# A change to a kernel

A Trainium2 kernel in raw Bass. Each change is traced through the code before it is run; then its result is given, and at the end why.

## The inputs

From the reference program:

~~~python
D_MODEL = 1024
BATCH = 1
SEQ = 512
DEPTH = 2
POOL_GROUPS = 4
POOL_WINDOWS = (2, 4, 8, 16)
POOL_WIDTH = 3 * D_MODEL // 8
POOL_GROUP_DIM = POOL_WIDTH // POOL_GROUPS
CONV_WIDTH = 3 * D_MODEL // 8
HEAD_DIM = 64
DIL_CONFIGS = ((128, 1), (512, 4), (2048, 16))
HEADS_PER_GROUP = 4
ATTN_HEADS = HEADS_PER_GROUP * len(DIL_CONFIGS)
ATTN_WIDTH = ATTN_HEADS * HEAD_DIM
ATTN_OUT_WIDTH = HEADS_PER_GROUP * HEAD_DIM
ROT_DIM = HEAD_DIM // 4
ROPE_THETA = 500000.0
QUERY_BLOCK = 128
N_BRANCHES = 3
IN_SPLITS = (POOL_WIDTH, CONV_WIDTH, CONV_WIDTH, CONV_WIDTH, ATTN_WIDTH, ATTN_WIDTH, ATTN_WIDTH, N_BRANCHES * D_MODEL)
IN_WIDTH = POOL_WIDTH + 3 * CONV_WIDTH + 3 * ATTN_WIDTH + N_BRANCHES * D_MODEL
MEM_LEN = 256
MEM_HEADS = 4
MEM_HEAD_DIM = D_MODEL // 8
MEM_WIDTH = MEM_HEADS * MEM_HEAD_DIM
D_FF = ((8 * D_MODEL // 3 + 127) // 128) * 128
CONV_K = 3
RMS_EPS = 1e-6
GRID_W = 64
CTX_LEN = 256
ROPE_THETA_2 = 10000.0
ROPE_FREQS = HEAD_DIM // 4
A_HEADS = 8
def setup_inputs(seed=0):
    out = dict(first_inputs(seed))
    for name, value in second_inputs(seed + 1).items():
        if name != "x":
            out[name + "_2"] = value
    return out
def setup_inputs(seed=0):
    import zlib
    import numpy as np
    out = dict(_drawn_inputs(seed))
    spreads = {}
    factors = {'b_mod_2': 2.853,
     'norm_g_2': 4.641,
     'qk_norm_a_2': 8.0,
     'diff_lambda_2': 5.485,
     'diff_subln_2': 8.0,
     'sink_c_2': 8.0,
     'rpb_d_2': 8.0}
    for name, (base, spread) in spreads.items():
        noise = np.random.default_rng([zlib.crc32(name.encode()), seed]).standard_normal(out[name].shape)
        drawn = base * np.exp(spread * noise) if base else spread * noise
        out[name] = __import__('jax').numpy.asarray(drawn.astype(out[name].dtype))
    for name, factor in factors.items():
        out[name] = (out[name] * factor).astype(out[name].dtype)
    return out
~~~

## The kernel

This version passes the check below. Parts that the changes do not touch are left out, as marked.

~~~python
from contextlib import ExitStack, contextmanager
import concourse.bass as bass
from concourse import mybir
ALU = mybir.AluOpType
ACT = mybir.ActivationFunctionType
AX = mybir.AxisListType
F32 = mybir.dt.float32
F32R = mybir.dt.float32r
I32 = mybir.dt.int32
P = 128
DEPTH = 2
D = 1024
KB = D // P
# ... lines 14 to 19 left out
HEADS = 4
QKV = 6
MIX_IN = 4 * POOL + 3 * QKV
FF = 2816 // P
DOWN_UNITS = -(-FF // KB)
C_BX, C_BB, C_BC, C_Q, C_K, C_V = POOL, 2 * POOL, 3 * POOL, 4 * POOL, 4 * POOL + QKV, 4 * POOL + 2 * QKV
G_MIX, G_MIXP, G_MEM, G_MEMP, G_KV, G_FFN, G_FFNP = (KB * i for i in range(7))
# ... lines 27 to 50 left out
BIAS_HEADS = 2 * HEADS
STAGED_AT = 13
LAG = 4
RAW_SLOTS = 4
SLOTS = 2
# ... lines 56 to 59 left out
    def at(self, name, more=0):
        return self.n[name] + more + self.var[name]
    def add(self, name, k=1):
        self.n[name] += k
# ... lines 64 to 75 left out
def build(nc, stream, modw, crow, x, mem, params1, positions, consts, poolw, masks, ctx, params2, small2, rope2, band, rpb, out):
    with ExitStack() as stack:
# ... lines 78 to 89 left out
        RAW = place("RAW", [P, RAW_SLOTS, D])
        WH = place("WH", [P, SLOTS, D], F32R)
        WL = place("WL", [P, SLOTS, D], F32R)
# ... lines 93 to 114 left out
        Z = top[0]
        HHI = place("HHI", [P, KB, T], F32R, at=Z)
        HLO = place("HLO", [P, KB, T], F32R, at=Z + KB * T)
# ... lines 118 to 150 left out
        VM = place("VM", [P, 2, HEADS * P], at=ZB + KB * TC)
        QM = place("QM", [P, HEADS, T], at=ZB + KB * TC + 2 * HEADS * P)
# ... lines 153 to 156 left out
        OMHI = place("OMHI", [P, HEADS, T], F32R, at=ZU)
        OMLO = place("OMLO", [P, HEADS, T], F32R, at=ZU + HEADS * T)
# ... lines 159 to 213 left out
        def third_home(name, at):
            return tuple(place(f"{name}_{part}", [P, D], F32R, at=at + j * D) for j, part in enumerate(("HIGH", "LOW")))
# ... lines 216 to 339 left out
        landed = [sem(f"landed{s}") for s in range(RAW_SLOTS)]
        high_split, split_ready, units_done = sem("high_split"), sem("split_ready"), sem("units_done")
# ... lines 342 to 355 left out
        mem_ready, layer_ready = sem("mem_ready"), sem("layer_ready")
        merge_done, gate_taken, ab_taken = sem("merge_done"), sem("gate_taken"), sem("ab_taken")
        conv_ready, silu_ready = sem("conv_ready"), sem("silu_ready")
        rows_in, in2, ctx_in = sem("rows_in"), sem("in2"), sem("ctx_in")
        modw_in = [sem(f"modw_in{s}") for s in range(2)]
        crow_in, crow_ready, mod_used = sem("crow_in"), sem("crow_ready"), sem("mod_used")
        lam_ready, y_squared = sem("lam_ready"), sem("y_squared")
        relu_ready, root_row, hsq_ready = sem("relu_ready"), sem("root_row"), sem("hsq_ready")
        qk_high, qk_staged, v_high, v_staged = sem("qk_high"), sem("qk_staged"), sem("v_high"), sem("v_staged")
        sq_summed = sem("sq_summed")
        y_zero = sem("y_zero")
        probs_summed, probs_inverse = sem("probs_summed"), sem("probs_inverse")
        of_taken, head_sum, head_normed, mr_ready = sem("of_taken"), sem("head_sum"), sem("head_normed"), sem("mr_ready")
        r_ready, scaled, combined, ptl_ready = sem("r_ready"), sem("scaled"), sem("combined"), sem("ptl_ready")
        full_scores, full_max, full_exp, full_inverse = sem("full_scores"), sem("full_max"), sem("full_exp"), sem("full_inverse")
        full_diag, full_turned, full_high, full_low = sem("full_diag"), sem("full_turned"), sem("full_high"), sem("full_low")
        full_values, full_out, full_out_low = sem("full_values"), sem("full_out"), sem("full_out_low")
        full_spread, full_norm, full_combined = sem("full_spread"), sem("full_norm"), sem("full_combined")
        full_kept, full_kept_low, full_first = sem("full_kept"), sem("full_kept_low"), sem("full_first")
        sub_stat, sub_logs, sub_root = sem("sub_stat"), sem("sub_logs"), sem("sub_root")
        sub_val, sub_high, sub_low = sem("sub_val"), sem("sub_high"), sem("sub_low")
        pair_scores, pair_max, pair_exp, pair_inverse = sem("pair_scores"), sem("pair_max"), sem("pair_exp"), sem("pair_inverse")
        pair_diag, pair_turned, pair_copied = sem("pair_diag"), sem("pair_turned"), sem("pair_copied")
        pair_spread, pair_norm = sem("pair_spread"), sem("pair_norm")
        pair_values, pair_out, pair_out_low = sem("pair_values"), sem("pair_out"), sem("pair_out_low")
        kept_high, kept_low, first_low = sem("kept_high"), sem("kept_low"), sem("first_low")
        grid_in, grid_ready = sem("grid_in"), sem("grid_ready")
        RAW_LAPS = tuple(f"lap{s}" for s in range(RAW_SLOTS))
        MARKS = ("sum", "of", "qkh", "qks", "vh", "vs", "r", "sc", "comb", "ptl", "modw0", "modw1", "crow", "modu", "relu", "y", "hsq", "bias", "in2", "units", "use0", "use1", "consts", "mem", "pool", "x", "sq", "sqt", "stat", "root", "val", "hi", "lo", "pooled", "mixed",
                 "vt", "vtr", "roped", "s", "max", "exp", "pt", "pts", "merge", "gate", "ab", "conv", "silu", "otd", "inverse", "sums", "w") + RAW_LAPS
        block = stack.enter_context(nc.Block())
        n_units = DEPTH * UNITS_1 + DEPTH * UNITS_2
        QUAD = {name: 1 for name in RAW_LAPS} | {"w": RAW_SLOTS}
        @block.sync
        def _(sp):
            sp.dma_start(ONES[:], consts[:, P:2 * P]).then_inc(ones_in, 16)
            sp.dma_start(COL[:], consts[:, 2 * P:2 * P + 16]).then_inc(ones_in, 16)
            for j in range(4):
                sp.dma_start(X[:, 2 * j:2 * j + 2, :], x[:, 2 * j:2 * j + 2, :]).then_inc(x_part[j], 16)
            sp.dma_start(PAR[:], params1).then_inc(par_in, 16)
            for s in range(RAW_SLOTS):
                sp.dma_start(RAW[:, s, :], stream[s, :, :]).then_inc(landed[s], 16)
            sp.dma_start(SIN[:].bitcast(I32), positions.partition_broadcast(P)).then_inc(consts_in, 16)
            sp.dma_start(IDENT[:], consts[:, 0:P]).then_inc(consts_in, 16)
            sp.dma_start(INV16[:].rearrange("p a b -> p (a b)"), consts[:, 2 * P + 16:2 * P + 64]).then_inc(consts_in, 16)
            sp.dma_start(MASK0[:], masks[:, 0:T + 3]).then_inc(consts_in, 16)
            sp.dma_start(MASK12[:], masks[:, T + 3:T + 3 + 2 * P]).then_inc(consts_in, 16)
            sp.dma_start(MEM[:], mem).then_inc(mem_in, 16)
            def stream_in(first, last):
                with sp.Fori(first, last) as i:
                    for s in range(RAW_SLOTS):
                        sp.wait_ge(split_ready, i * RAW_SLOTS + (s + 1 - RAW_SLOTS))
                        sp.dma_start(RAW[:, s:s + 1, :], stream[bass.ds(i * RAW_SLOTS + s, 1), :, :].rearrange("u p n -> p u n")).then_inc(landed[s], 16)
            stream_in(1, n_units // RAW_SLOTS)
            for u in range(n_units // RAW_SLOTS * RAW_SLOTS, n_units + SPLIT_AHEAD):
                sp.wait_ge(split_ready, u + 1 - RAW_SLOTS)
                sp.dma_start(RAW[:, u % RAW_SLOTS, :], stream[u, :, :]).then_inc(landed[u % RAW_SLOTS], 16)
            result = out.rearrange("(k p) t -> p k t", p=P)
            pieces = ((0, 2), (2, 4), (4, 6), (6, 7), (7, 8))
            for k0, k1 in pieces:
                sp.wait_ge(x_ready, DEPTH * 3 * KB + DEPTH * 2 * KB - KB + k1)
                sp.dma_start(result[:, k0:k1, :], X[:, k0:k1, :]).then_inc(stored, 16)
            sp.wait_ge(stored, 16 * len(pieces))
        @block.gpsimd
        def _(pool):
            for l in range(DEPTH):
                before_up = (l + 1) * UNITS_1 - DOWN_UNITS * KB - 2 * FF
                if l:
                    pool.wait_ge(mod_used, l * MOD_LAYER)
                pool.wait_ge(units_done, before_up - 2 * HEADS - KB)
                for v in range(2):
                    pool.dma_start(CROW[v][:], crow[v * D:(v + 1) * D].partition_broadcast(P)).then_inc(crow_in, 16)
                pool.wait_ge(units_done, before_up + 1)
                for u in range(MOD_LAYER):
                    if u >= 2:
                        pool.wait_ge(mod_used, l * MOD_LAYER + u - 1)
                    pool.dma_start(MODW[u % 2][:], modw[l * MOD_LAYER + u, :, :]).then_inc(modw_in[u % 2], 16)
            def keep_low(dst, src, hi, n):
                pool.wait_ge(kept_high, n)
                nc.gpsimd.tensor_tensor(dst, src, hi.bitcast(F32), ALU.subtract).then_inc(kept_low, 1)
            def grid_bias(j):
                pool.wait_ge(grid_in, 64 * (j + 1))
                for h in range(2):
                    b = GRID_BIAS[j % 2][h].rearrange("p (d c) -> p d c", c=HD)
                    nc.gpsimd.tensor_tensor(b, b, CMASK[:].unsqueeze(1).to_broadcast([P, DR, HD]), ALU.add).then_inc(grid_ready, 1)
            def full_keep_low(what, j):
                held, c = keep_of(what, j)
                pool.wait_ge(full_kept, KEEPS.index((what, j)) + 1)
                nc.gpsimd.tensor_tensor(U2R[:, c, :], U2[:, c, :], held.bitcast(F32), ALU.subtract).then_inc(full_kept_low, 1)
            def full_output(k):
                j, qb = k // FULL_QB, k % FULL_QB
                q = slice(qb * P, (qb + 1) * P)
                pool.wait_ge(full_out, k + 1)
                nc.gpsimd.tensor_copy(H2HI[:, j, q], FULL_O[:, k % 2, :])
                pool.drain()
                nc.gpsimd.tensor_tensor(H2LO[:, j, q], FULL_O[:, k % 2, :], H2HI[:, j, q].bitcast(F32), ALU.subtract).then_inc(full_out_low, 1)
            for k in range(FULL_PAIRS + 2):
                if k < FULL_PAIRS:
                    if 2 <= k < 26:
                        pool.wait_ge(full_spread, k - 1)
                    if k >= 26:
                        pool.wait_ge(full_turned, TURNED_FROM[k - 2][0] + 1)
                    for h in range(2 if plain(k) else 1):
                        pool.wait_ge(full_inverse, 2 * k + h + 1)
                        r = MX[:, 4 + 2 * (k % 2) + h:5 + 2 * (k % 2) + h]
                        nc.gpsimd.tensor_scalar(FULL_DIAG[:, k % 2, h, :], IDENT[:], r, None, ALU.mult).then_inc(full_diag, 1)
                if k >= 2 and plain(k - 2):
                    full_output(k - 2)
                for what in "qk":
                    if (k - 1, what) in KEEP_AT:
                        full_keep_low(*KEEP_AT[k - 1, what])
            def zero_outputs(l):
                pool.wait_ge(x_ready, KB * (DEPTH * 3 + 2 * l + 1))
                nc.gpsimd.memset(Y2[:], 0.0).then_inc(y_zero, 1)
            zero_outputs(0)
            def pair_output(k):
                c = k % 4 * P
                hi, lo = H2HI[:, k // 4, c:c + P], H2LO[:, k // 4, c:c + P]
                pool.wait_ge(pair_out, k + 1)
                nc.gpsimd.tensor_copy(hi, PAIR_O[:, k % 2, :])
                pool.drain()
                nc.gpsimd.tensor_tensor(lo, PAIR_O[:, k % 2, :], hi.bitcast(F32), ALU.subtract).then_inc(pair_out_low, 1)
            kept = 2
            for k in range(PAIRS):
                j, qb = k // 4, k % 4
                for h in range(2):
                    pool.wait_ge(pair_inverse, 2 * k + h + 1)
                    nc.gpsimd.tensor_scalar(PAIR_DIAG[:, k % 2, h, :], IDENT[:], pair_inverse_of(k, h), None, ALU.mult).then_inc(pair_diag, 1)
                if k >= 2:
                    pair_output(k - 2)
                if j < 7 and qb == 1:
                    kept += 1
                    keep_low(U2R[:, Q_CHUNK[j + 1], :], U2[:, Q_CHUNK[j + 1], :], PAIR_QH[j + 1], kept)
                if 3 <= j < 7 and qb == 2:
                    kept += 1
                    keep_low(U2R[:, K_CHUNK[j + 1], :], U2[:, K_CHUNK[j + 1], :], PAIR_KH[j + 1], kept)
                if k == 2:
                    grid_bias(0)
                if 4 <= j < 7 and qb == 2:
                    grid_bias(j - 3)
            for k in (PAIRS - 2, PAIRS - 1):
                pair_output(k)
            zero_outputs(1)
        @block.tensor
        def _(pe):
            m = Marks(*MARKS)
            def products(out, slot, b, hi, lo, start, stop):
                nc.tensor.matmul(out, WH[:, slot, b * P:(b + 1) * P], hi, start=start, stop=False)
                nc.tensor.matmul(out, WH[:, slot, b * P:(b + 1) * P], lo, start=False, stop=False)
                return nc.tensor.matmul(out, WL[:, slot, b * P:(b + 1) * P], hi, start=False, stop=stop)
            def unit_in():
                pe.wait_ge(split_ready, m.at("units", 1))
                return m.n["units"] % SLOTS
# ... lines 509 to 536 left out
            def chunk_pair(hi, lo, lag=LAG):
                slots = [(m.n["units"] + x) % SLOTS for x in range(2)]
                keep_clock(16)
                pe.wait_ge(split_ready, m.at("units", 2))
                for slot in slots:
                    set_in(slot)
                for k in range(KB + lag):
                    if k < KB:
                        m.add("lo")
                        pe.wait_ge(lo_ready, m.at("lo"))
                        last = products(bank(3 * slots[0]), slots[0], k, hi[:, k, :], lo[:, k, :], k == 0, k == KB - 1)
                        if k == KB - 1:
                            unit_out(last)
                    if k >= lag:
                        last = products(bank(3 * slots[1]), slots[1], k - lag, hi[:, k - lag, :], lo[:, k - lag, :], k == lag, k == KB + lag - 1)
                unit_out(last)
            def keep_clock(count):
                for _ in range(count):
# ... lines 555 to 581 left out
            for l in range(DEPTH):
                chunk_pair(HHI, HLO, 1)
                if l == 0:
                    memory_sums()
                chunk_third(HHI, HLO, THIRD_MIX)
                chunk(HHI, HLO)
                with m.loop(pe, (C_V - 4) // 2, units=2, use0=1, use1=1):
                    chunk(HHI, HLO)
                    chunk(HHI, HLO)
# ... lines 591 to 607 left out
                for c in range(QKV):
# ... lines 609 to 612 left out
                    chunk(HHI, HLO)
# ... lines 614 to 650 left out
                def gate_unit(bk, before=0, halfway=None):
# ... lines 652 to 655 left out
                    for k in range(KB):
                        if k == KB // 2 and halfway is not None:
                            halfway()
                        last = products(bank(bk), slot, k, HHI[:, k, :], HLO[:, k, :], k == 0, k == KB - 1)
# ... lines 660 to 678 left out
                            last = products(bank(bk), slot, 2 * c + k, BHI[:, 2 * POOL + k, :], BLO[:, 2 * POOL + k, :], k == 0, k == 1)
                    unit_out(last)
                for q in range(3 * KB):
                    if q == 0:
                        m.add("lo", 2 * POOL)
                        pe.wait_ge(lo_ready, m.at("lo"))
                    if q == 1:
                        sets_idle()
                        m.add("roped", 2 * QKV)
                        pe.wait_ge(roped, m.at("roped"))
                    if q == 0:
                        v_transposed(3)
                    if q == 1:
                        v_transposed(4)
                        v_transposed(5)
                        m.add("vtr", 4)
                        pe.wait_ge(vt_ready, m.at("vtr"))
                    if q == 2:
                        m.add("vtr", 2)
                        pe.wait_ge(vt_ready, m.at("vtr"))
                    if q % 2 == 0 and 2 <= q <= 16:
                        if q >= 4:
                            probs_in()
                        scores(q // 2 - 1)
                    def probs_and_values():
                        if q % 2 and 3 <= q <= 17:
                            transposed()
                        if q % 2 == 0 and 4 <= q <= 18:
                            if q == 18:
                                probs_in()
                            if q == 12:
                                pe.wait_ge(lo_ready, m.at("lo", 1))
                            values(q // 2 - 2)
                    if q == 19:
                        m.add("max", 16)
                    first = q // 3 % 3
                    if q % 3 == 0:
                        gate_unit(4 + first, 0, probs_and_values)
                    elif q % 3 == 1:
                        pool_and_conv_taken()
                        gate_unit(4 + (first + 1) % 3, 1, probs_and_values)
                    else:
                        pool_and_conv_unit((4 + (first + 2) % 3, 4 + first), probs_and_values)
                gate_unit(6)
                m.add("lo", 2)
                pe.wait_ge(lo_ready, m.at("lo"))
                attention_unit((0, 1, 2, 3))
                gate_unit(7, 1)
                gate_unit(6, 1)
                pool_and_conv_taken()
                attention_unit((4, 5, 1, 2))
                for i in range(3, KB):
                    gate_unit(6 + i % 2, 1)
                pe.wait_ge(merge_done, m.at("merge", 4))
                m.add("merge", KB)
                chunk(MHI, MLO, ready=True)
                for _ in range(KB - 1):
                    chunk(MHI, MLO)
                statistics(T)
                m.add("sq", KB)
                m.add("max", 16)
                m.add("mem", KB)
                pe.wait_ge(mem_ready, m.at("mem"))
                for _ in range(KB):
                    chunk(NHI, NLO, TC)
                statistics(T)
                sets_idle()
                for c in range(2):
                    for hh in range(HEADS):
                        last = nc.tensor.transpose(PS[:, 1 + c, hh * P:(hh + 1) * P], KV[:, HEADS + hh, c * P:(c + 1) * P], IDENT[:])
                    last.then_inc(vt_done, 1)
                m.add("vtr", 2)
                chunk_pair(HHI, HLO)
                def scores_m(h):
                    if h >= 2:
                        pe.wait_ge(mem_exp, HEADS * l + h - 1)
                    pe.wait_ge(taken[h % 2], m.at(f"use{h % 2}", 1))
                    for qb in range(4):
                        last = nc.tensor.matmul(memory_scores(h)[:, qb // 2, qb % 2, :], QM[:, h, qb * P:(qb + 1) * P], KV[:, h, :], start=True, stop=True)
                    last.then_inc(mem_scores, 1)
                def turned_m(h):
                    pe.wait_ge(mem_normed, HEADS * l + h + 1)
                    if h:
                        pe.wait_ge(mem_copied, HEADS * l + h)
                    else:
                        pe.wait_ge(vt_ready, m.at("vtr"))
                    for b in range(2):
                        for qb in range(4):
                            last = nc.tensor.transpose(MEM_TURNED[:, b, qb * P:(qb + 1) * P], MEM_P[:, h % 2, qb, b * P:(b + 1) * P], IDENT[:])
                    last.then_inc(mem_turned, 1)
                def output_ready(h):
                    pe.wait_ge(lo_ready, m.at("lo", h + 1))
                def values_m(h):
                    if h == 0:
                        set_in(0)
                    if h == 1:
                        output_ready(0)
                    if h == 2:
                        pe.wait_ge(mem_exp, HEADS * l + 3)
                    pe.wait_ge(mem_copied, HEADS * l + h + 1)
                    for b in range(2):
                        last = nc.tensor.matmul(memory_out(h), VM[:, b, h * P:(h + 1) * P], MEM_PT[:, h % 2, b, :], start=b == 0, stop=b == 1)
                    last.then_inc(mem_values, 1)
                def between():
                    turned_m(1)
                    values_m(0)
                scores_m(0)
                scores_m(1)
                chunk(HHI, HLO)
                turned_m(0)
                scores_m(2)
                chunk(HHI, HLO, halfway=between)
                turned_m(2)
                values_m(1)
                scores_m(3)
                values_m(2)
                def out_m(x, c, k):
                    return products(bank(3 * x + c), x, 4 * c + k, OMHI[:, k, :], OMLO[:, k, :], k == 0, k == HEADS - 1)
                assert m.n["units"] % SLOTS == 0
                pe.wait_ge(split_ready, m.at("units", 2))
                set_in(1)
                output_ready(1)
                for x in range(2):
                    for k in range(2):
                        out_m(x, 0, k)
                pe.wait_ge(mem_exp, HEADS * (l + 1))
                for k in range(2):
                    out_m(1, 1, k)
                turned_m(3)
                output_ready(2)
                for x, c in ((0, 0), (1, 0), (1, 1)):
                    out_m(x, c, 2)
                values_m(3)
                for k in range(3):
                    out_m(0, 1, k)
                output_ready(3)
                m.add("lo", HEADS)
                for x in range(2):
                    for c in range(2):
                        last = out_m(x, c, 3)
                    unit_out(last)
                for _ in range(HEADS - 2):
                    slot = unit_in()
                    set_in(slot)
                    for b in range(KB):
# ... lines 824 to 828 left out
                chunk_pair(HHI, HLO, 1)
                chunk_third(HHI, HLO, THIRD_UP)
                chunk(HHI, HLO)
                with m.loop(pe, FF - 2, units=2, use0=1, use1=1):
                    chunk(HHI, HLO)
                    chunk(HHI, HLO)
# ... lines 835 to 849 left out
            def chunk2(hi, lo, full, ready=False):
# ... lines 851 to 853 left out
                for k in range(KB):
# ... lines 855 to 858 left out
                    for o, c in parts:
                        nc.tensor.matmul(o, WH[:, slot, w], hi[:, k, c], start=k == 0, stop=False, skip_group_check=True)
                        nc.tensor.matmul(o, WH[:, slot, w], lo[:, k, c], start=False, stop=False, skip_group_check=True)
                    for o, c in parts:
                        last = nc.tensor.matmul(o, WL[:, slot, w], hi[:, k, c], start=False, stop=k == KB - 1, skip_group_check=True)
# ... lines 864 to 875 left out
            def chunk2_pair(hi, lo, fulls):
                slots = [(m.n["units"] + x) % SLOTS for x in range(2)]
                keep_clock(16)
                pe.wait_ge(split_ready, m.at("units", 2))
                for slot in slots:
                    set_in(slot)
                def part(x, k):
                    parts = ((bank(3 * slots[x]), slice(0, T)), (bank(3 * slots[x] + 1, TC), slice(T, TA)))[:2 if fulls[x] else 1]
                    w = slice(k * P, (k + 1) * P)
                    for o, c in parts:
                        nc.tensor.matmul(o, WH[:, slots[x], w], hi[:, k, c], start=k == 0, stop=False, skip_group_check=True)
                        nc.tensor.matmul(o, WH[:, slots[x], w], lo[:, k, c], start=False, stop=False, skip_group_check=True)
                    for o, c in parts:
                        last = nc.tensor.matmul(o, WL[:, slots[x], w], hi[:, k, c], start=False, stop=k == KB - 1, skip_group_check=True)
# ... lines 890 to 904 left out
            def attention_pairs(between):
# ... lines 906 to 953 left out
                for k in range(-1, PAIRS + 1):
# ... lines 955 to 963 left out
                    if k == PAIRS - 1:
                        between()
            def attention_full():
# ... lines 967 to 992 left out
                def turned(n, banks):
# ... lines 994 to 999 left out
                    for b in banks:
                        if bank_user(n, b) is not None:
                            taken_out(bank_user(n, b))
                        for _, at, h, c, adds in (p for p in u.parts if p[0] == b):
# ... lines 1004 to 1067 left out
                assert m.n["units"] % SLOTS == 0
                pe.wait_ge(split_ready, m.at("units", 2))
# ... lines 1070 to 1077 left out
            def out_products(slot, ks, logs):
# ... lines 1079 to 1081 left out
                for k in ks:
# ... lines 1083 to 1085 left out
                    for o, c in parts:
                        nc.tensor.matmul(o, WH[:, slot, w], H2HI[:, k, c], start=k == 0, stop=False, skip_group_check=True)
                        nc.tensor.matmul(o, WH[:, slot, w], H2LO[:, k, c], start=False, stop=False, skip_group_check=True)
                    for o, c in parts:
                        last = nc.tensor.matmul(o, WL[:, slot, w], H2HI[:, k, c], start=False, stop=k == KB - 1, skip_group_check=True)
# ... lines 1091 to 1106 left out
            for l in range(DEPTH):
# ... lines 1108 to 1129 left out
                else:
# ... lines 1131 to 1138 left out
                    slot = m.n["units"] % SLOTS
                    assert slot == 0
                    pe.wait_ge(split_ready, m.at("units", 1))
# ... lines 1142 to 1161 left out
        def _(act):
            m = Marks(*MARKS)
            A = nc.scalar.activation
            def unit_wait():
                m.add("units")
                act.wait_ge(units_done, m.at("units"))
                return (m.n["units"] - 1) % SLOTS
            def split_high(home=None):
                s, d = m.n["w"] % RAW_SLOTS, m.n["w"] % SLOTS
                m.add(f"lap{s}")
                m.add("w")
                act.wait_ge(landed[s], m.at(f"lap{s}") * 16)
                before = SLOTS if home is None else SLOTS + 1
                if m.n["w"] > before:
                    act.wait_ge(units_done, m.at("w", -before))
                A(WH[:, d, :] if home is None else home[0][:], RAW[:, s, :], ACT.Copy).then_inc(high_split, 1)
# ... lines 1178 to 1225 left out
            def norm_high(n=T):
                for k in range(KB):
                    high(HHI[:, k, :], HVAL[:, k, 0:n])
# ... lines 1229 to 1243 left out
            for _ in range(SPLIT_AHEAD):
# ... lines 1245 to 1248 left out
            for l in range(DEPTH):
# ... lines 1250 to 1356 left out
                def exps_m(h):
                    act.wait_ge(mem_max, HEADS * l + h + 1)
# ... lines 1359 to 1362 left out
                def copied_m(h):
                    act.wait_ge(mem_turned, HEADS * l + h + 1)
                    A(MEM_PT[:, h % 2, :, :], MEM_TURNED, ACT.Copy).then_inc(mem_copied, 1)
                def output_high(h):
                    act.wait_ge(mem_values, HEADS * l + h + 1)
# ... lines 1368 to 1384 left out
                def of_mo(k, dst, n):
# ... lines 1386 to 1388 left out
                    p = (m.n["units"] - 1) % SLOTS
# ... lines 1390 to 1590 left out
            for l in range(DEPTH):
# ... lines 1592 to 1604 left out
                for t, c in enumerate(IN_ORDER):
# ... lines 1606 to 1615 left out
                    if t in (STAGED_AT, STAGED_AT + 1):
                        c = 4 * (t - STAGED_AT)
                        if l == 0:
                            held, _ = keep_of("qk"[t - STAGED_AT], 0)
# ... lines 1620 to 1653 left out
                def down_taken():
                    with m.loop(act, KB // 4, units=4, **QUAD):
                        for _ in range(4):
# ... lines 1657 to 1663 left out
                with m.loop(act, QUARTERS - 2, units=2 * KB, use0=KB, use1=KB, val=KB, w=2 * KB, **{name: 2 * KB // RAW_SLOTS for name in RAW_LAPS}):
# ... lines 1665 to 1677 left out
        def _(dve):
# ... lines 1679 to 1684 left out
            def split_low(home=None):
                s, d = m.n["w"] % RAW_SLOTS, m.n["w"] % SLOTS
                m.add(f"lap{s}")
                m.add("w")
                dve.wait_ge(high_split, m.at("w"))
                high_at, low_at = (WH[:, d, :], WL[:, d, :]) if home is None else (home[0][:], home[1][:])
                TT(low_at, RAW[:, s, :], high_at.bitcast(F32), ALU.subtract).then_inc(split_ready, 1)
# ... lines 1692 to 1715 left out
            def low(dst, src, hi):
                m.add("hi")
                dve.wait_ge(hi_ready, m.at("hi"))
                TT(dst, src, hi.bitcast(F32), ALU.subtract).then_inc(lo_ready, 1)
            def norm_apply(gain):
                dve.drain()
                for k in range(KB + 1):
                    if k < KB:
                        STT(HVAL[:, k, :], X[:, k, :], par(gain + k), RS[:, 0:T], ALU.mult, ALU.mult).then_inc(val_ready, 1)
                    if k:
                        low(HLO[:, k - 1, :], HVAL[:, k - 1, :], HHI[:, k - 1, :])
            def residual(gain, add, between=None):
                for k in range(0, KB, 2):
                    for b in (k, k + 1):
                        STT(Y[:, b, :], Y[:, b, :], par(gain + b), RS[:, 0:T], ALU.mult, ALU.mult)
                    dve.drain()
                    for b in (k, k + 1):
                        TT(X[:, b, :], X[:, b, :], Y[:, b, :], ALU.add).then_inc(x_ready, 1)
                    if k and add:
                        for b in (k - 2, k - 1):
                            add_squares(b, T, sq_arrived)
                    if between is not None:
                        between()
                if add:
                    for b in (KB - 2, KB - 1):
                        add_squares(b, T, sq_arrived)
                else:
                    m.add("sq", KB)
# ... lines 1744 to 1748 left out
            for _ in range(SPLIT_AHEAD):
                split_low()
            split_low(THIRD_MIX)
            root_inverse(T)
            def rope_tables():
# ... lines 1754 to 1767 left out
                split_low()
# ... lines 1769 to 1774 left out
            for l in range(DEPTH):
# ... lines 1776 to 1783 left out
                def split_behind(c):
                    while m.n["w"] < first + SPLIT_AHEAD + c + 1:
                        split_low()
# ... lines 1787 to 1791 left out
                for c in range(POOL):
# ... lines 1793 to 1805 left out
                    for r, w in rows:
                        STT(U[r, c, :], PU[r, w, 16:], COL[r, 4 + c:5 + c], PU[r, 0, 16:], ALU.mult, ALU.subtract)
# ... lines 1808 to 1810 left out
                        TT(U[r, c, 0:16], PU[r, w, 16:32], PU[r, 0, 16:32], ALU.subtract)
# ... lines 1812 to 1841 left out
                for c in range(POOL):
                    m.add("hi")
                    dve.wait_ge(hi_ready, m.at("hi"))
                    STT(BLO[:, c, :], bank((1, 2, 4)[c]), par(C_SCALE + c), BHI[:, c, :].bitcast(F32), ALU.mult, ALU.subtract).then_inc(lo_ready, 1)
# ... lines 1846 to 1856 left out
                    TTR(PB[:, half, T:TA], FLAT[:, c + T:c + TA], MASK12[:], 1.0, MX[:, 0:1], ALU.add, ALU.max, MX[:, 1:2])
                    dve.drain()
                    TS(MX[:, 2 + half:3 + half], MX[:, 1:2], -HD ** -0.5, None, ALU.mult).then_inc(max_ready, 1)
                def inverses_1():
                    m.add("sums", 2)
                    dve.wait_ge(probs_summed, m.at("sums"))
                    nc.vector.reciprocal(MX[:, 4:6], DEN[:, 0:2]).then_inc(probs_inverse, 1)
                def pool_and_conv_merged(i):
                    m.add("gate", 2)
                    dve.wait_ge(gate_taken, m.at("gate"))
                    m.add("units", 3)
                    dve.wait_ge(units_done, m.at("units"))
                    STT(PART[:, i, :], GATE[:, 0, :], 1.0, bank(4 + (i + 2) % 3), ALU.add, ALU.mult)
                    STT(MERGE[:], GATE[:, 1, :], 1.0, bank(4 + i % 3), ALU.add, ALU.mult).then_inc(ab_taken, 1)
                    dve.drain()
                    TT(PART[:, i, :], PART[:, i, :], MERGE[:], ALU.add)
                for q in range(3 * KB):
                    if q and q % 3 == 0:
                        pool_and_conv_merged(q // 3 - 1)
                    if q % 2 == 0 and 2 <= q <= 16:
                        maxima_1(q // 2 - 1, 0)
                        maxima_1(q // 2 - 1, 1)
                    if q:
                        split_low()
                    if q % 2 == 0 and 2 <= q <= 16:
                        inverses_1()
                    if q in (11, 19):
                        jj = q // 19
                        low(BLO[:, 2 * POOL + jj, :].rearrange("p (i r) -> p r i", r=4), bank(7).rearrange("p (r i) -> p r i", r=4),
                            BHI[:, 2 * POOL + jj, :].rearrange("p (i r) -> p r i", r=4))
                    if q == 22:
                        m.add("mem", 16)
                        dve.wait_ge(mem_in, m.at("mem", 16))
                        dve.wait_ge(mr_ready, 1)
                        for k in range(KB):
                            STT(MEM[:, k, :], MEM[:, k, :], par(G_KV + k), MR[:], ALU.mult, ALU.mult).then_inc(val_ready, 1)
                        for k in range(KB):
                            m.add("hi")
                            dve.wait_ge(hi_ready, m.at("hi"))
                            TT(NLO[:, k, :], MEM[:, k, :], NHI[:, k, :].bitcast(F32), ALU.subtract).then_inc(mem_ready, 1)
                pool_and_conv_merged(KB - 1)
                split_low()
                for i in range(KB):
                    m.add("gate")
                    m.add("units")
                    if i == 0:
                        split_low()
                        m.add("units")
                    dve.wait_ge(gate_taken, m.at("gate"))
                    dve.wait_ge(units_done, m.at("units"))
                    STT(MT[:, i % 2, :], GATE[:, i % 2, :], 1.0, bank((0, 1, 2, 3, 4, 5, 1, 2)[i]), ALU.add, ALU.mult)
                    dve.drain()
                    TT(MT[:, i % 2, :], MT[:, i % 2, :], PART[:, i, :], ALU.add).then_inc(merge_done, 1)
                    split_low()
                    m.add("hi")
                    dve.wait_ge(hi_ready, m.at("hi"))
                    STT(MLO[:, i, :], MT[:, i % 2, :], 0.5, MHI[:, i, :].bitcast(F32), ALU.mult, ALU.subtract).then_inc(lo_ready, 1)
                    if i == 2:
                        split_low()
                        m.add("units")
                    dve.drain()
                def post(gain, next_gain, third, last=False):
                    root_inverse(T)
                    residual(gain, False)
                    if not last:
                        split_low(third)
                        root_inverse(T)
                    if next_gain is not None:
                        norm_apply(next_gain)
                for k in range(KB):
                    add_squares(k, T, y_arrived)
                    split_low()
                root_inverse(T)
                def split_two():
                    for _ in range(2):
                        split_low()
                residual(G_MIXP, True, between=split_two)
                m.add("use0", 4)
                m.add("use1", 4)
                m.add("units", KB + KB)
                root_inverse(T)
                norm_apply(G_MEM)
                def maximum_m(h):
                    dve.wait_ge(mem_scores, HEADS * l + h + 1)
                    dve.sem_inc(passed, 1)
                    nc.vector.reduce_max(NEG_MAX[:, h % 2, :].rearrange("p (b q) -> p b q", q=2), memory_scores(h), AX.X, negate=True).then_inc(mem_max, 1)
                def normed_m(h):
                    dve.wait_ge(mem_exp, HEADS * l + h + 1)
                    nc.vector.reciprocal(MEM_INV[:, h % 2, :], MEM_DEN[:, h % 2, :])
                    dve.drain()
                    p = MEM_P[:, h % 2, :, :]
                    TT(p, p, MEM_INV[:, h % 2, :].unsqueeze(2).to_broadcast([P, 4, TC]), ALU.mult).then_inc(mem_normed, 1)
                def output_low(h):
                    low(OMLO[:, h, :], memory_out(h), OMHI[:, h, :])
                split_low()
                split_low()
                maximum_m(0)
                maximum_m(1)
                normed_m(0)
                normed_m(1)
                split_low()
                maximum_m(2)
                normed_m(2)
                output_low(0)
                split_low()
                output_low(1)
                maximum_m(3)
                normed_m(3)
                output_low(2)
                output_low(3)
                m.add("use0", 2)
                m.add("use1", 2)
                m.add("units", HEADS)
                def mo_arrived(k):
                    if k == 1:
                        m.add("sq")
                        dve.wait_ge(sq_ready, m.at("sq"))
                    if k % 2:
                        m.add(f"use{k // 2 % 2}")
                        dve.wait_ge(taken[k // 2 % 2], m.at(f"use{k // 2 % 2}", 1))
                    else:
                        m.add("sq")
                        dve.wait_ge(sq_ready, m.at("sq"))
                for k in range(KB):
                    add_squares(k, T, mo_arrived)
                    if k % 2:
                        split_low()
                m.add("units", HEADS)
                post(G_MEMP, G_FFN, THIRD_UP)
                dve.drain()
                nc.vector.memset(UA[:, 0, 0:8], 0.0)
                m.add("crow", 2)
                def modulation(u, v, s):
                    if v == 0:
                        m.add(f"modw{s}")
                        dve.wait_ge(modw_in[s], m.at(f"modw{s}") * 16)
                    dve.sem_inc(passed, 1)
                    TTR(MODW[s][:] if v else FLAT[:, 6 * T:6 * T + D], MODW[s][:], CROW[v][:], 1.0, 0.0, ALU.mult, ALU.add, MODT[:, s, v:v + 1])
                    if v == 1:
                        dve.drain().then_inc(mod_used, 1)
                        nc.vector.tensor_copy(MODL[:, u, :], MODT[:, s:s + 1, :])
                dve.wait_ge(crow_ready, m.at("crow"))
                def hidden_units(j, b, split=True):
                    m.add("use0")
                    dve.wait_ge(taken[0], m.at("use0", 1))
                    TS(FC[:, 0, :], UA[:, 0, 8:8 + T], PL[:, bass.ds(j + C_CONVF + 2 * FF, 1)], None, ALU.mult)
                    dve.drain()
                    STT(FC[:, 0, :], UA[:, 0, 7:7 + T], PL[:, bass.ds(j + C_CONVF + FF, 1)], FC[:, 0, :], ALU.mult, ALU.add)
                    dve.drain()
                    STT(FC[:, 0, :], UA[:, 0, 6:6 + T], PL[:, bass.ds(j + C_CONVF, 1)], FC[:, 0, :], ALU.mult, ALU.add).then_inc(conv_ready, 1)
                    split_low()
# ... lines 2008 to 2014 left out
                    if split:
                        split_low()
# ... lines 2017 to 2026 left out
                for k in range(KB):
                    for part in range(DOWN_UNITS - (k == KB - 1)):
                        split_low()
                        for _ in range(1 + (part == 0 and (k < MOD_LAYER - FF - DOWN_UNITS * KB or k == KB - 1))):
# ... lines 2031 to 2034 left out
                split_low()
# ... lines 2036 to 2049 left out
            def lam_done():
                dve.wait_ge(lam_ready, 2)
                TT(LM[:, 4:5], LM[:, 3:4], LM[:, 2:3], ALU.subtract)
# ... lines 2053 to 2064 left out
            def norm_apply2(l, part, full):
                dve.drain()
                for k in range(KB + 1):
# ... lines 2068 to 2071 left out
                    if k:
# ... lines 2073 to 2075 left out
                        for v, c in spans(full):
                            last = STT(H2LO[:, b, c], H2VAL[:, b, c], MOD[:, l * MODS + part * KB + b, v:v + 1],
                                       H2HI[:, b, c].bitcast(F32), ALU.add, ALU.subtract)
# ... lines 2079 to 2100 left out
            def attention_full():
# ... lines 2102 to 2150 left out
                for j in range(4):
                    dve.wait_ge(sub_high, j + 1)
                    TT(H2LO[:, 4 + j, :], SUB_O[j], H2HI[:, 4 + j, :].bitcast(F32), ALU.subtract).then_inc(sub_low, 1)
# ... lines 2154 to 2197 left out
            for l in range(DEPTH):
                full = l == 0
                n2 = TA if full else T
                split_low(THIRD_IN2)
# ... lines 2202 to 2208 left out
                for t, c in enumerate(IN_ORDER):
                    if t != 1:
                        split_low()
# ... lines 2212 to 2223 left out
                    if t == STAGED_AT + 2 and l == 0:
                        dve.wait_ge(full_kept, 2)
                        TT(U2R[:, 0, :], U2[:, 0, :], FULL_QH[0].bitcast(F32), ALU.subtract)
                        TT(U2R[:, 4, :], U2[:, 4, :], FULL_KH[0].bitcast(F32), ALU.subtract).then_inc(full_first, 1)
                    if t == STAGED_AT + 2 and l:
                        dve.wait_ge(kept_high, 2)
                        TT(U2R[:, 0, 0:T], U2[:, 0, 0:T], PAIR_QH[0].bitcast(F32), ALU.subtract)
                        TT(U2R[:, 4, :], U2[:, 4, :], PAIR_KH[0].bitcast(F32), ALU.subtract).then_inc(first_low, 1)
# ... lines 2232 to 2241 left out
                for k in range(KB):
                    add_squares(k, n2, y_arrived)
                    split_low()
                root_inverse(n2)
                residual2(l, 2, full)
                split_low(THIRD_MLP)
# ... lines 2248 to 2251 left out
                def hidden_squared_of(j, p, split=True):
# ... lines 2253 to 2258 left out
                    if split:
                        split_low()
                    m.add("hi")
                    dve.wait_ge(hi_ready, m.at("hi"))
                    TT(GLO[:, bass.ds(j, 1), 0:n2], TMP[:, p:p + 1, 0:n2], GHI[:, bass.ds(j, 1), 0:n2].bitcast(F32),
                       ALU.subtract).then_inc(lo_ready, 1)
# ... lines 2265 to 2277 left out
                def outputs_added():
                    with m.loop(dve, KB // 4, units=4, use0=2, use1=2, **QUAD) as i:
                        for c in range(4):
                            output_added(bass.ds(4 * i + c, 1), c % 2)
                            split_low()
# ... lines 2283 to 2286 left out
                with m.loop(dve, QUARTERS - 2, units=2 * KB, use0=KB, use1=KB, relu=KB, hi=KB, w=2 * KB, **{name: 2 * KB // RAW_SLOTS for name in RAW_LAPS}):
# ... lines 2288 to 2290 left out
                for k in range(KB):
                    output_added(slice(k, k + 1), k % 2)
                    if k < KB - 1:
                        split_low()
# ... lines 2295 to 2297 left out
                split_low()
# ... lines 2299 to 2301 left out
def kernel(**inputs):
# ... lines 2303 to 2311 left out
    for l in range(DEPTH):
# ... lines 2313 to 2323 left out
        units += [np.concatenate([mo[2 * u], mo[2 * u + 1]], axis=1) for u in range(HEADS)]
# ... lines 2325 to 2358 left out
    rpb[:2 * HEADS, :, 48:48 + 31] = a["rpb_d_2"][0]
# ... lines 2360 to 2411 left out
~~~

## The check

Each version is built for the chip and then run in the instruction-level simulator with its race detector on. The run must end, and the outputs must be finite and agree with the reference within bounds. A version can fail by a data race, a semaphore race, a deadlock, NaN or inf, wrong values, a read of memory that it has not written, or a refusal by the build. The simulator fills memory that was never written with NaN and refuses most reads of bytes that still belong to an earlier tile.

## Change 1, to the kernel above

~~~diff
--- before.py
+++ after.py
@@ -425,6 +425,11 @@
                 pool.wait_ge(units_done, before_up - 2 * HEADS - KB)
                 for v in range(2):
                     pool.dma_start(CROW[v][:], crow[v * D:(v + 1) * D].partition_broadcast(P)).then_inc(crow_in, 16)
+                first_kv = before_up - 2 * HEADS - KB
+                for u in range(first_kv + 2, first_kv + KB):
+                    d, s = u % SLOTS, u % RAW_SLOTS
+                    pool.wait_ge(high_split, u + 1)
+                    nc.gpsimd.tensor_tensor(WL[:, d, :], RAW[:, s, :], WH[:, d, :].bitcast(F32), ALU.subtract).then_inc(split_ready, 1)
                 pool.wait_ge(units_done, before_up + 1)
                 for u in range(MOD_LAYER):
                     if u >= 2:
@@ -1927,10 +1932,13 @@
                     add_squares(k, T, y_arrived)
                     split_low()
                 root_inverse(T)
-                def split_two():
-                    for _ in range(2):
-                        split_low()
-                residual(G_MIXP, True, between=split_two)
+                residual(G_MIXP, True)
+                for _ in range(KB - 2):
+                    m.add(f"lap{m.n['w'] % RAW_SLOTS}")
+                    m.add("w")
+                dve.wait_ge(split_ready, m.at("w"))
+                for _ in range(2):
+                    split_low()
                 m.add("use0", 4)
                 m.add("use1", 4)
                 m.add("units", KB + KB)
~~~

### Trace

1. Hunks, in order.
- Hunk 1, gpsimd, once per layer `l`: after the two CROW DMAs, six subtracts for units `first_kv+2` to `first_kv+7`. Each waits `high_split >= u+1`, reads `RAW[:, u%4]` and `WH[:, u%2]`, writes `WL[:, u%2]` and increments `split_ready`.
- Hunk 2, vector: `residual(G_MIXP, True)` loses `between=split_two`, so eight `split_low` calls go. In their place the `lap` and `w` marks advance six times, `dve.wait_ge(split_ready, m.at("w"))` follows, then two `split_low()`.

2. Does `first_kv` name the first KV unit? After the eight KV chunks the tensor engine runs `chunk_pair` (2), two `chunk` calls (2), two output units (`for x in range(2)`), and `HEADS - 2` = 2 more. That is 8 = `2 * HEADS` units before the up-projection. So `before_up - 8 - 8` is the zero-based index F of the first KV unit, in both layers.

3. Which splits did the removed calls make? Work forward from F, taking a two-unit lead. The y loop's eight splits end at F+1, and the residual's eight are F+2 to F+9. Then come two splits (F+10, F+11), one (F+12), one (F+13), four in the `mo_arrived` loop (F+14 to F+17), then `THIRD_UP` as F+18. The tensor engine runs KV F to F+7, QM F+8 to F+11, output F+12 to F+15, the up pair F+16 and F+17, and the third at F+18. This matches. Pool takes F+2 to F+7, vector F+8 and F+9. No unit is lost or doubled.

4. Are slots and counts right? `split_low` takes `s`, `d` from `w` before the add and waits for `high_split` at `w` after it. For unit u that is `u%4`, `u%2` and `u+1`, exactly Pool's values. The laps loop uses `m.n['w'] % RAW_SLOTS` before `m.add("w")`, the same order as in `split_low`.

5. Are the operands legal on Pool? All three are SBUF tiles; PSUM is not involved. Output to an F32R tile from fp32 inputs is already done by `keep_low` and `full_keep_low`. Shapes are all [128, 1024]. This is legal.

6. Is `WL[:, d]` free when Pool writes it? Unit u's `split_high` waits `units_done >= w - 2` = u-1, so unit u-2, which used the same slot, is finished. `high_split` carries that to Pool. First trip u=F+2: F done. Middle trip F+4: F+2 done. Last trip F+7: F+5 done. The older WL write by vector for F is reached through the tensor engine's wait on F. The address reuse is ordered if each `split_ready` wait means its own unit.

7. RAW reuse: sync reloads the slot of unit u after `split_ready >= u+1-4`. For unit F+5 (slot of F+1) it waits for F+2; for F+6 (slot of F+2), F+3. These depend wholly on increments arriving in unit order.

8. Can vector and Pool increments of `split_ready` change places at the start? Vector's last split before the handover is F+1, meant to raise the count from F+1 to F+2. Pool's first is F+2, meant to raise it to F+3. Pool's waits are `units_done >= F` and `high_split >= F+3`. The second needs `units_done >= F+1`, meaning unit F is done.

9. Does completion of F imply vector's split of F+1? The tensor engine's `unit_in` for F waits `split_ready >= F+1`, met by the split of F, not of F+1. Its `mem_ready` wait comes from vector's earlier q == 22 work. `statistics(T)` follows the y squares; vector's `add_squares(7)` stands before the F+1 `split_low`, so even a wait on those squares leaves that split pending. High F+1 precedes high F+2 on scalar, but that says nothing of vector's low subtract.

10. So this state is open: vector is still in the F+1 subtract while the tensor engine has finished F, scalar has made high F+2, and Pool subtracts F+2. If Pool's increment arrives first, the count is F+2 with F+1's low half not written. The tensor engine's wait `split_ready >= F+2` for unit F+1 passes and it reads `WL[:, (F+1)%2]` under vector's write. Sync's wait for F+2 can likewise let a DMA overwrite `RAW[:, (F+1)%4]` under vector's read. The engines run independent streams, as the Trainium skill's architecture page says, so only a semaphore chain would forbid it.

11. Could a left-out line close it? The scalar code between the y phase and high F+2 is left out. If scalar waited there for `x_ready` of this residual, vector's F+1 split, earlier in program order, would be ordered. That line is not printed. Among printed lines neither Pool's waits nor `split_high`'s waits contain vector's F+1 increment.

12. Handback: vector waits `split_ready >= F+8`, which needs all six Pool increments, then splits F+8. Vector's own earlier increments are in its stream. Sound.

13. Deadlock? Pool needs only `units_done` and `high_split`; neither waits for `mod_used` of this layer. Vector's residual may wait for squares from scalar, scalar for unit completions, the tensor engine for Pool's splits. Pool has no direct wait for vector there, and the `high_split` that it needs for unit u waits for unit u-2, an earlier one, so no cycle is visible. In layer 1, `mod_used >= MOD_LAYER` is reached in layer 0's feed-forward part, before F. The MODW DMAs still follow `before_up + 1`, after unit F+7. No hang.

14. Values: the same subtraction in fp32, with the same operands. No memory is read unwritten if the order holds.

15. Weighing: mapping, slots, operands, handback and progress hold. The handover from vector to Pool lacks a wait for `split_ready >= F+2`; two engines increment one semaphore with no printed order, while the tensor engine and sync wait for the values between. In normal timing vector's F+1 split should be early, so wrong values are unlikely, but a race detector would flag the unordered increments. The forecast is a semaphore race, tempered by the unseen scalar lines.

Verdict before the run: it fails with a semaphore race (chance of passing: 36 in 100).

### Result

The version failed with a semaphore race.

~~~text
SemaphoreRace: Pool (I-278) increments semaphore 105:split_ready from 74 to 75 and is not ordered after SP (I-23310)'s wait for it >= 74, which can be met by DVE (I-18269) (incremented it to 74) and also by this update: on hardware the wait may pass after either.
~~~

## Trying a fix

Step 10 found this fault: vector's split of unit 73 raises `split_ready` to 74, and Pool's split of unit 74 raises it to 75 with no order between them. With `first_kv` = 72, Pool must wait for `first_kv + 2` = 74 before its six subtracts.

~~~diff
--- before.py
+++ after.py
@@ -427,4 +427,5 @@
                     pool.dma_start(CROW[v][:], crow[v * D:(v + 1) * D].partition_broadcast(P)).then_inc(crow_in, 16)
                 first_kv = before_up - 2 * HEADS - KB
+                pool.wait_ge(split_ready, first_kv + 2)
                 for u in range(first_kv + 2, first_kv + KB):
                     d, s = u % SLOTS, u % RAW_SLOTS
~~~

Every Pool increment now follows vector's increment to 74, which SP's wait counted, and the handback already waits for all six. Vector reaches that split without needing Pool's, so no cycle appears. The remaining risk is a buffer that left-out scalar or tensor lines reuse under the order that the splits inside the residual used to give; printed lines show no such reuse, so a pass is likelier than not. Chance of passing: 77 in 100.

The patched version passed the check.

The run confirms that ordering Pool's first increment after vector's last one settles the reported race, and no second fault showed in the check; the patched version was not run on a chip. The patch cures the fault and keeps Pool's six subtracts. It gives up the overlap of Pool's subtract for unit 74 with vector's for unit 73. The same line serves both layers, and the handback already had its wait, so no other printed place needs mending.

## Why change 1 failed

For a wait for at least a count, an increment that it did not count is safe when it is ordered after the wait, or after the increments that the wait counted. This is a settled rule of the race check. Pool's waits on `units_done` and `high_split` gave neither. Before the change `split_low` on vector was the only source of `split_ready`, so program order on one engine gave the second kind.

On a chip, if Pool's update overtook vector's for unit 73, SP would reload `RAW[:, 1]` under vector's read. Engines share no order but semaphores. By the rule, the report means that Pool's increment is not ordered after vector's either, so this harm is possible; whether it would happen was not run.

The trace in hindsight. The forecast was right. Steps 7, 8 and 10 decided it, and they hold. The result names SP as the waiter, which step 10 foresaw; it names no tensor engine wait. Step 11's doubt rested on left-out scalar lines; the report shows that they do not supply the missing order. The wait for `split_ready >= F+2` that step 15 found missing orders Pool after vector, not after SP's wait, and the patched version passed with it: order after the counted increment is enough. Step 12's "Sound" agrees with that run, since vector's increments after the handback follow the Pool increments that a wait on them counts.

To carry over. When part of a counted sequence moves to another engine on the same semaphore, check at the handover, for each wait that the new engine's first increment could also help to meet, that this increment is ordered after the wait or after the increments that the wait counts. Where the old engine's increments are all on compute instructions, as those of `split_low` are, ordering it after the last of them gives the second for all the waits that count only the old engine's increments.
